# Reordering of the decay exponentials in the mixer, the dense layer-norm wait, and the router, modulation and gate work before the expert loop

A Trainium2 kernel in raw Bass, reviewed for correctness before it was run.

## The reference

~~~python
import jax, jax.numpy as jnp
from jax import lax
import numpy as np
D_MODEL = 1024
BATCH = 1
SEQ = 256
DEPTH = 2
MIX_WIDTH = D_MODEL
A_HEADS = 8
A_HEAD_DIM = 64
IDX_HEADS = 8
IDX_DIM = 64
TOPK_MAX = 256
Q_BLOCK = 128
B_HEADS = 4
B_KEY_DIM = 64
B_VAL_DIM = 128
GATE_RANK = 16
GATE_TAU = 16.0
CHUNK = 64
D_FF = 2816
N_EXPERTS = 8
TOP_K_EXPERTS = 2
MOE_BLOCK = 256
N_DENSE = (DEPTH + 1) // 2
N_MOE = DEPTH // 2
DN_ALPHA = (2 * DEPTH) ** 0.25
DN_BETA = (8 * DEPTH) ** -0.25
NORM_EPS = 1e-5
A_Q_W = A_HEADS * A_HEAD_DIM
A_K_W = A_HEAD_DIM
A_V_W = A_HEAD_DIM
I_Q_W = IDX_HEADS * IDX_DIM
I_K_W = IDX_DIM
I_W_W = IDX_HEADS
B_Q_W = B_HEADS * B_KEY_DIM
B_K_W = B_HEADS * B_KEY_DIM
B_V_W = B_HEADS * B_VAL_DIM
B_G_W = B_HEADS * B_VAL_DIM
B_A_W = GATE_RANK
SEG_WIDTHS = (A_Q_W, A_K_W, A_V_W, I_Q_W, I_K_W, I_W_W, B_Q_W, B_K_W, B_V_W, B_G_W, B_A_W)
VALUE_SEGS = (2, 8)
PROJ_WIDTH = A_Q_W + A_K_W + A_V_W + I_Q_W + I_K_W + I_W_W + B_Q_W + B_K_W + B_V_W + B_G_W + B_A_W
kernel_name = 'hybrid_dsa_gla_deepnorm_moe'
def _split_points():
    pts, acc = [], 0
    for w in SEG_WIDTHS[:-1]:
        acc += w
        pts.append(acc)
    return pts
def layer_norm(x, g, b):
    xf = x.astype(jnp.float32)
    mu = jnp.mean(xf, axis=-1, keepdims=True)
    var = jnp.mean(jnp.square(xf - mu), axis=-1, keepdims=True)
    y = (xf - mu) * lax.rsqrt(var + NORM_EPS) * g.astype(jnp.float32) + b.astype(jnp.float32)
    return y.astype(x.dtype)
def rms_norm(x, g):
    xf = x.astype(jnp.float32)
    y = xf * lax.rsqrt(jnp.mean(jnp.square(xf), axis=-1, keepdims=True) + NORM_EPS)
    return (y * g.astype(jnp.float32)).astype(x.dtype)
def alibi_slopes(n):
    return jnp.exp2(-8.0 * jnp.arange(1, n + 1, dtype=jnp.float32) / n)
def dsa_attention(q, k, v, q_idx, k_idx, w_idx):
    bsz, L = q.shape[0], q.shape[1]
    k_top = min(TOPK_MAX, L // 4)
    n_blocks = L // Q_BLOCK
    slopes = alibi_slopes(A_HEADS)
    key_pos = jnp.arange(L)
    scale = A_HEAD_DIM ** -0.5
    idx_scale = IDX_DIM ** -0.5
    k_idx_f = k_idx.astype(jnp.float32)
    gather = jax.vmap(lambda table, ids: table[ids])
    def block(i):
        t0 = i * Q_BLOCK
        qb = lax.dynamic_slice_in_dim(q, t0, Q_BLOCK, axis=1)
        qib = lax.dynamic_slice_in_dim(q_idx, t0, Q_BLOCK, axis=1)
        wib = lax.dynamic_slice_in_dim(w_idx, t0, Q_BLOCK, axis=1)
        qpos = t0 + jnp.arange(Q_BLOCK)
        s_idx = jnp.einsum('bthd,bsd->bths', qib.astype(jnp.float32), k_idx_f) * idx_scale
        scores = jnp.einsum('bth,bths->bts', wib.astype(jnp.float32), jax.nn.relu(s_idx))
        causal = key_pos[None, :] <= qpos[:, None]
        scores = jnp.where(causal[None], scores, -jnp.inf)
        _, sel = lax.top_k(scores, k_top)
        k_sel = gather(k, sel)
        v_sel = gather(v, sel)
        dist = (qpos[None, :, None] - sel).astype(jnp.float32)
        logits = jnp.einsum('bthd,btkd->bthk', qb, k_sel).astype(jnp.float32) * scale
        logits = logits - slopes[None, None, :, None] * dist[:, :, None, :]
        logits = jnp.where((dist >= 0)[:, :, None, :], logits, -jnp.inf)
        p = jax.nn.softmax(logits, axis=-1)
        return jnp.einsum('bthk,btkd->bthd', p.astype(v.dtype), v_sel)
    outs = lax.map(block, jnp.arange(n_blocks))
    return outs.transpose(1, 0, 2, 3, 4).reshape(bsz, L, A_HEADS * A_HEAD_DIM)
def gla(q, k, v, log_a):
    bsz, L = q.shape[0], q.shape[1]
    nc = L // CHUNK
    def to_chunks(z):
        return z.astype(jnp.float32).reshape(bsz, nc, CHUNK, B_HEADS, -1).transpose(1, 0, 3, 2, 4)
    qc = to_chunks(q) * (B_KEY_DIM ** -0.5)
    kc, vc, gc = to_chunks(k), to_chunks(v), to_chunks(log_a)
    tri = jnp.tril(jnp.ones((CHUNK, CHUNK), dtype=bool))
    def step(state, inp):
        qi, ki, vi, gi = inp
        b = jnp.cumsum(gi, axis=2)
        b_last = b[:, :, -1:, :]
        inter = jnp.einsum('bhtd,bhde->bhte', qi * jnp.exp(b), state)
        diff = b[:, :, :, None, :] - b[:, :, None, :, :]
        decay = jnp.exp(jnp.where(tri[None, None, :, :, None], diff, -jnp.inf))
        attn = jnp.einsum('bhtd,bhsd,bhtsd->bhts', qi, ki, decay)
        out = inter + jnp.einsum('bhts,bhse->bhte', attn, vi)
        new_state = jnp.exp(b_last)[:, :, 0, :, None] * state + \
            jnp.einsum('bhsd,bhse->bhde', ki * jnp.exp(b_last - b), vi)
        return new_state, out
    init = jnp.zeros((bsz, B_HEADS, B_KEY_DIM, B_VAL_DIM), jnp.float32)
    _, outs = lax.scan(step, init, (qc, kc, vc, gc))
    return outs.transpose(1, 0, 3, 2, 4).reshape(bsz, L, B_HEADS, B_VAL_DIM).astype(q.dtype)
def hybrid_mixer(h, w_in, w_a2, b_a, gla_g, w_out):
    bsz, L, _ = h.shape
    proj = h @ w_in
    aq, ak, av, iq, ik, iw, bq, bk, bv, bg, ba = jnp.split(proj, _split_points(), axis=-1)
    y_a = dsa_attention(
        aq.reshape(bsz, L, A_HEADS, A_HEAD_DIM), ak, av,
        iq.reshape(bsz, L, IDX_HEADS, IDX_DIM), ik, iw * (IDX_HEADS ** -0.5))
    log_a = jax.nn.log_sigmoid((ba @ w_a2 + b_a).astype(jnp.float32)) / GATE_TAU
    o = gla(bq.reshape(bsz, L, B_HEADS, B_KEY_DIM), bk.reshape(bsz, L, B_HEADS, B_KEY_DIM),
            bv.reshape(bsz, L, B_HEADS, B_VAL_DIM), log_a.reshape(bsz, L, B_HEADS, B_KEY_DIM))
    o = rms_norm(o, gla_g) * jax.nn.silu(bg.reshape(bsz, L, B_HEADS, B_VAL_DIM))
    y = jnp.concatenate([y_a, o.reshape(bsz, L, B_HEADS * B_VAL_DIM)], axis=-1)
    return y @ w_out
def swiglu(h, w_gate, w_up, w_down):
    return (jax.nn.silu(h @ w_gate) * (h @ w_up)) @ w_down
def moe_swiglu(h, w_router, b_router, we_gate, we_up, we_down):
    bsz, L, d = h.shape
    n_tok = bsz * L
    xf = h.reshape(n_tok, d)
    logits = (xf @ w_router + b_router).astype(jnp.float32)
    top_val, top_idx = lax.top_k(logits, TOP_K_EXPERTS)
    gates = jax.nn.softmax(top_val, axis=-1)
    n_assign = n_tok * TOP_K_EXPERTS
    e_flat = top_idx.reshape(-1)
    tok_flat = jnp.repeat(jnp.arange(n_tok, dtype=jnp.int32), TOP_K_EXPERTS)
    g_flat = gates.reshape(-1)
    order = jnp.argsort(e_flat)
    e_sorted = e_flat[order]
    counts = jnp.bincount(e_flat, length=N_EXPERTS)
    padded = ((counts + MOE_BLOCK - 1) // MOE_BLOCK) * MOE_BLOCK
    start = jnp.cumsum(counts) - counts
    pstart = jnp.cumsum(padded) - padded
    pend = pstart + padded
    dest = pstart[e_sorted] + (jnp.arange(n_assign) - start[e_sorted])
    n_blocks = -(-n_assign // MOE_BLOCK) + N_EXPERTS
    n_rows = n_blocks * MOE_BLOCK
    buf_tok = jnp.zeros((n_rows,), jnp.int32).at[dest].set(tok_flat[order])
    buf_gate = jnp.zeros((n_rows,), jnp.float32).at[dest].set(g_flat[order])
    blk_expert = jnp.minimum(
        jnp.searchsorted(pend, jnp.arange(n_blocks) * MOE_BLOCK, side='right'), N_EXPERTS - 1)
    def run_block(args):
        toks, gts, e = args
        y = swiglu(xf[toks], we_gate[e], we_up[e], we_down[e])
        return y * gts[:, None].astype(y.dtype)
    yb = lax.map(run_block, (buf_tok.reshape(n_blocks, MOE_BLOCK),
                             buf_gate.reshape(n_blocks, MOE_BLOCK), blk_expert))
    out = jax.ops.segment_sum(yb.reshape(n_rows, d), buf_tok, num_segments=n_tok)
    return out.reshape(bsz, L, d)
def setup_inputs(seed: int = 0) -> dict:
    key = jax.random.key(seed)
    ks = jax.random.split(key, 20)
    f32 = jnp.float32
    nrm = lambda k, shape: jax.random.normal(k, shape, f32)
    col_scale = jnp.concatenate([
        jnp.full((w,), DN_BETA if i in VALUE_SEGS else 1.0, f32) for i, w in enumerate(SEG_WIDTHS)])
    return {
        'x': nrm(ks[0], (BATCH, SEQ, D_MODEL)),
        'c': nrm(ks[1], (BATCH, D_MODEL)),
        'w_in': nrm(ks[2], (DEPTH, D_MODEL, PROJ_WIDTH)) * (D_MODEL ** -0.5) * col_scale,
        'w_a2': nrm(ks[3], (DEPTH, GATE_RANK, B_HEADS * B_KEY_DIM)) * (GATE_RANK ** -0.5),
        'b_a': 0.1 * nrm(ks[4], (DEPTH, B_HEADS * B_KEY_DIM)),
        'gla_norm_g': 1.0 + 0.1 * nrm(ks[5], (DEPTH, B_VAL_DIM)),
        'w_out': nrm(ks[6], (DEPTH, MIX_WIDTH, D_MODEL)) * (MIX_WIDTH ** -0.5) * DN_BETA,
        'w_mod': nrm(ks[7], (DEPTH, D_MODEL, 6 * D_MODEL)) * (D_MODEL ** -0.5) * 0.1,
        'b_mod': 0.01 * nrm(ks[8], (DEPTH, 6 * D_MODEL)),
        'ln_g': 1.0 + 0.1 * nrm(ks[9], (DEPTH, 2, D_MODEL)),
        'ln_b': 0.02 * nrm(ks[10], (DEPTH, 2, D_MODEL)),
        'ffn_w_gate': nrm(ks[11], (N_DENSE, D_MODEL, D_FF)) * (D_MODEL ** -0.5),
        'ffn_w_up': nrm(ks[12], (N_DENSE, D_MODEL, D_FF)) * (D_MODEL ** -0.5),
        'ffn_w_down': nrm(ks[13], (N_DENSE, D_FF, D_MODEL)) * (D_FF ** -0.5) * DN_BETA,
        'w_router': nrm(ks[14], (N_MOE, D_MODEL, N_EXPERTS)) * (D_MODEL ** -0.5),
        'b_router': 0.01 * nrm(ks[15], (N_MOE, N_EXPERTS)),
        'moe_w_gate': nrm(ks[16], (N_MOE, N_EXPERTS, D_MODEL, D_FF)) * (D_MODEL ** -0.5),
        'moe_w_up': nrm(ks[17], (N_MOE, N_EXPERTS, D_MODEL, D_FF)) * (D_MODEL ** -0.5),
        'moe_w_down': nrm(ks[18], (N_MOE, N_EXPERTS, D_FF, D_MODEL)) * (D_FF ** -0.5) * DN_BETA,
    }
def reference(x, c, w_in, w_a2, b_a, gla_norm_g, w_out, w_mod, b_mod, ln_g, ln_b,
              ffn_w_gate, ffn_w_up, ffn_w_down, w_router, b_router,
              moe_w_gate, moe_w_up, moe_w_down):
    c_act = jax.nn.silu(c)
    for l in range(DEPTH):
        mod = (c_act @ w_mod[l] + b_mod[l])[:, None, :]
        sh1, sc1, g1, sh2, sc2, g2 = jnp.split(mod, 6, axis=-1)
        h = x * (1.0 + sc1) + sh1
        y = hybrid_mixer(h, w_in[l], w_a2[l], b_a[l], gla_norm_g[l], w_out[l])
        x = layer_norm(DN_ALPHA * x + (1.0 + g1) * y, ln_g[l, 0], ln_b[l, 0])
        h = x * (1.0 + sc2) + sh2
        if l % 2 == 0:
            j = l // 2
            y = swiglu(h, ffn_w_gate[j], ffn_w_up[j], ffn_w_down[j])
        else:
            j = l // 2
            y = moe_swiglu(h, w_router[j], b_router[j], moe_w_gate[j], moe_w_up[j], moe_w_down[j])
        x = layer_norm(DN_ALPHA * x + (1.0 + g2) * y, ln_g[l, 1], ln_b[l, 1])
    return x
_drawn_inputs = setup_inputs
def setup_inputs(seed=0):
    import zlib
    import numpy as np
    out = dict(_drawn_inputs(seed))
    spreads = {}
    factors = {'b_a': 4.067, 'b_mod': 2.701, 'b_router': 21.744}
    for name, (base, spread) in spreads.items():
        noise = np.random.default_rng([zlib.crc32(name.encode()), seed]).standard_normal(out[name].shape)
        drawn = base * np.exp(spread * noise) if base else spread * noise
        out[name] = __import__('jax').numpy.asarray(drawn.astype(out[name].dtype))
    for name, factor in factors.items():
        out[name] = (out[name] * factor).astype(out[name].dtype)
    return out
~~~

## The kernel before

This version passed the check below.

Parts that the change does not touch are left out, as marked.

~~~python
from contextlib import ExitStack
import concourse.bass as bass
from concourse import mybir
F32 = mybir.dt.float32
F32R = mybir.dt.float32r
I32 = mybir.dt.int32
ALU = mybir.AluOpType
ACT = mybir.ActivationFunctionType
AX = mybir.AxisListType
P = 128
D = 1024
KT = D // P
T = 256
TT = T // P
DEPTH = 2
A_HEADS = 8
TOPK = min(256, T // 4)
B_HEADS = 4
B_DV = 128
RANK = 16
D_FF = 2816
FC = 256
STEPS = D_FF // FC
NE = 8
GATHER_AT = (7, 9)
UNITC = 256
ALPHA = (2 * DEPTH) ** 0.25
EPS = 1e-5
NEG = -1.0e30
FILL = -1.0e38
TAKEN = -3.0e38
SQ = 64 ** -0.5
BLK = 32
NBLK = P // BLK
AQ, AK, AV, IQ, IK, IW, BQ, BK, BV, BG, BA = 0, 512, 576, 640, 1152, 1216, 1224, 1480, 1736, 2248, 2760
U_IQ0, U_IQ1, U_IKW, U_AQ0, U_AQ1, U_AKV, U_BQ, U_BK, U_BA, U_BV0, U_BV1, U_BG0, U_BG1 = range(13)
W_IN_UNITS = [(IQ, 256), (IQ + 256, 256), (IK, 72), (AQ, 256), (AQ + 256, 256), (AK, 128), (BQ, 256),
              (BK, 256), (BA, RANK), (BV, 256), (BV + 256, 256), (BG, 256), (BG + 256, 256)]
NIN = len(W_IN_UNITS)
NU = NIN + D // UNITC
MOD_ROWS = [(l, a, k) for l in range(DEPTH) for a in range(0 if l else 2, 6) for k in range(KT)]
ROWS_L0 = 4 * KT
ROWS_AT_UNIT = {1: 3, 2: 3, 3: 3, 4: 3, 5: 4, 10: 3, 11: 3, 12: 3, 13: 3, 14: 4}
ROWS_STEP = 4
MOD_AT_STEP = {2 * a + 1: a for a in range(5)}
HEAD_GROUPS = [(0, range(0, 4), 128), (0, range(4, 8), 128)] + [(1, range(2 * g, 2 * g + 2), 256) for g in range(4)]
NG = len(HEAD_GROUPS)
def hybrid_decoder(nc, x, c, w_in, w_a2, b_a, gla_norm_g, w_out, w_mod, b_mod, ln_g, ln_b,
# ... lines 49 to 51 left out
    with ctx:
        top = [16640]
        def place(name, shape, dt=F32, at=None):
            size = 4
            for n in shape[1:]:
# ... lines 57 to 62 left out
        def sem(name):
            return ctx.enter_context(nc.semaphore(name))
# ... lines 65 to 187 left out
        bank = [ctx.enter_context(nc.psum_tensor(f"bank{i}", [P, 512], F32)) for i in range(8)]
# ... lines 189 to 221 left out
        def _(sp):
            for k in range(KT):
                sp.dma_start(mod_first[:, k, :], w_mod[0, k * P:(k + 1) * P, 0:2 * D]).then_inc(mod_ld[k], 16)
                if k >= KT - TT:
                    t = k - (KT - TT)
                    sp.dma_start(x_sb[:, t, :], x[0, t * P:(t + 1) * P, :]).then_inc(s["x_ld"], 16)
            def load_mod_rows(rows):
                for n in rows:
# ... lines 230 to 273 left out
            sp.wait_ge(s["yT_L"], 8)
            def load_gate_up(e, st, slot, rows_split=None):
                f = slice(st * FC, (st + 1) * FC)
                sp.dma_start(raw_g[slot][:], mg[e, :, f].rearrange("(k p) f -> p k f", p=P)).then_inc(m_ld["g"][slot], 16)
# ... lines 278 to 308 left out
            for t in range(TT):
                sp.wait_ge(s["x_ln"], 7 + t)
                sp.dma_start(out[0, t * P:(t + 1) * P, :], x_sb[:, t, :]).then_inc(s["stored"], 16)
            sp.wait_ge(s["stored"], 16 * TT)
        @block.gpsimd
        def _(pool):
# ... lines 315 to 323 left out
            pool.dma_start(wr[:], w_router[0].rearrange("(k p) e -> p k e", p=P)).then_inc(s["small_ld"], 16)
            pool.dma_start(br_row[:], b_router[0:1, :].broadcast_to([P, NE])).then_inc(s["small_ld"], 16)
            link(pool.memset(ident[:], 0.0))
            link(pool.affine_select(out=ident[:], in_=ident[:], compare_op=ALU.not_equal, fill=1.0, base=0,
# ... lines 328 to 388 left out
        def _(act):
            A = nc.scalar.activation
# ... lines 391 to 412 left out
            def evacuate(l, u):
# ... lines 414 to 416 left out
                if u in (U_IQ0, U_IQ1):
                    last = A(iqT[:, 2 * u:2 * u + 2, :], two, ACT.Copy, scale=SQ)
                elif u in (U_AQ0, U_AQ1):
                    v = u - U_AQ0
                    last = A(aqT[:, 2 * v:2 * v + 2, :], two, ACT.Copy, scale=SQ)
                elif u in (U_IKW, U_AKV):
                    act.wait_ge(s["pads"], l + 1)
# ... lines 424 to 426 left out
                    if u == U_IKW:
                        last = A(iw[:], b[:, T:T + 16].rearrange("p (t h) -> p t h", t=2), ACT.Copy, scale=8 ** -0.5)
                    else:
                        last = A(av[:], b[:, T:T + 128].rearrange("p (t h) -> p t h", t=2), ACT.Copy)
                elif u == U_BQ:
                    last = A(bqT[:], two, ACT.Copy, scale=SQ)
                elif u == U_BK:
                    last = A(bkT[:], two, ACT.Copy)
                elif u == U_BA:
                    last = A(baT[0:RANK, :], b[0:RANK, 0:T], ACT.Copy)
                elif u in (U_BV0, U_BV1):
                    v = u - U_BV0
                    last = A(bv[:, :, v * 256:v * 256 + 256], two, ACT.Copy)
# ... lines 440 to 443 left out
            def high_of_tokens(ph):
                for h in range(2):
                    act.wait_ge(s["hfull"], ph * KT + 4 * h + 4)
                    A(hT_H[:, 4 * h:4 * h + 4, :], hfull[:, 4 * h:4 * h + 4, :], ACT.Copy).then_inc(s["hT_H"], 1)
            def gate_row(ph, base=4, row=g_row):
                for h in range(2):
                    act.wait_ge(s["g_ps"], 2 * ph + h + 1)
                    A(row[:, h * 512:h * 512 + 512], bank[base + h][:], ACT.Copy).then_inc(s["g_row"], 1)
            def mixer(l):
# ... lines 453 to 455 left out
                for u in range(NIN):
# ... lines 457 to 460 left out
                            act.wait_ge(s["idx_ps"], l * NG + k + 1)
                            if k >= 2:
                                act.wait_ge(s["idxacc"], l * NG + k - 1)
                            A(relu[k % 2][:], bank[k % 4][:], ACT.Relu).then_inc(s["relu"], 1)
                    if u == U_BV0:
                        act.wait_ge(s["z_ps"], l + 1)
                        for pr in range(2):
                            last = A(dec0[:, pr, :], bank[0][:, pr * T:(pr + 1) * T], ACT.Abs,
                                     bias=cols[:, 104 + 2 * l + pr:105 + 2 * l + pr])
                        link(last)
                        link(A(dec0[:], dec0[:], ACT.Exp, scale=-1.0))
                        A(dec0[:], dec0[:], ACT.Ln, bias=1.0).then_inc(s["az"], 1)
                act.wait_ge(s["decay"], l + 1)
                A(dec0[:], dec0[:], ACT.Exp).then_inc(s["qe"], 1)
                for pr in range(2):
                    A(kx[:, pr, :], bT[:, pr, 0:P], ACT.Exp, scale=-1.0, bias=bT[:, pr, P - 1:P])
                    A(dec1[:, pr, 0:P], bT[:, pr, P:T], ACT.Exp, bias=nb127[:, pr:pr + 1]).then_inc(s["kx_e"], 1)
                for pr in range(2):
                    act.wait_ge(s["kfac_rd"], 2 * l + pr + 1)
                    A(kfac[:, pr], kfac[:, pr], ACT.Exp).then_inc(s["ke"], 1)
                act.wait_ge(s["at_ps"], 3 * l + 3)
                A(at_sb[:, 2, :], bank[2][:], ACT.Copy).then_inc(s["at_sb"], 1)
                for t in range(TT):
                    act.wait_ge(s["o_ps"], l * TT + t + 1)
                    ob = bank[3] if t == 0 else bank[0]
                    for h in range(B_HEADS):
                        last = A(relu[t][:, h * B_DV:(h + 1) * B_DV], ob[:, h * B_DV:(h + 1) * B_DV], ACT.Square,
                                 accum_out=ssq[:, t, h:h + 1])
                    last.then_inc(s["ssq"], 1)
                for t in range(TT):
                    act.wait_ge(s["nmax"], l * TT + t + 1)
                    for h in range(A_HEADS):
                        last = A(prob[t][:, h, :], prob[t][:, h, :], ACT.Exp, bias=nmax[:, t, h:h + 1],
                                 accum_out=rsum[:, t, h:h + 1])
                    last.then_inc(s["pexp"], 1)
# ... lines 496 to 503 left out
                for u in range(NIN + 2, NU):
                    conv_unit(l, u)
                    if u == NIN + 2:
                        gate_row(2 * l, 0)
            mixer(0)
            def dense_conv_gu(q):
# ... lines 510 to 513 left out
                else:
                    act.wait_ge(s["f_gu"], 2 * (q - 1))
                for i, (k, raw) in enumerate((("g", raw_g), ("u", raw_u))):
                    act.wait_ge(f_ld[k][q % 2], 16 * (q // 2 + 1))
                    A(gu_H[q % 2][:, :, i * FC:(i + 1) * FC], raw[q % 2][:], ACT.Copy).then_inc(s["f_guH"], 1)
            dense_conv_gu(0)
            gate_row(1)
            high_of_tokens(1)
            for q in range(STEPS + 1):
# ... lines 523 to 529 left out
                if q >= 1:
                    act.wait_ge(f_ld["d"][(q - 1) % 2], 16 * ((q - 1) // 2 + 1))
                    for j in range(2):
                        if q >= 2:
                            act.wait_ge(s["f_d"], 4 * (q - 1))
                        A(d_H[:, j, :], raw_d[(q - 1) % 2][:, j, :], ACT.Copy).then_inc(s["f_dH"], 1)
                    act.wait_ge(s["f_t"], 2 * (q - 1) + 2)
                    if q >= 2:
                        act.wait_ge(s["f_d"], 4 * (q - 1))
                    A(hidT_H[:, 1], bank[7][:, 0:256].rearrange("p (a t) -> p a t", a=2), ACT.Copy).then_inc(s["f_tH"], 1)
                if q < STEPS:
# ... lines 541 to 545 left out
                    if q >= 1:
                        act.wait_ge(s["f_d"], 4 * (q - 1) + 2)
                    A(hidT_H[:, 0], bank[4][:, 0:256].rearrange("p (a t) -> p a t", a=2), ACT.Copy).then_inc(s["f_tH"], 1)
            mixer(1)
            def moe_conv_gu(q, it2):
                if q:
                    act.wait_ge(s["m_gu"], it2 * (2 * STEPS) + q)
                for i, (k, raw) in enumerate((("g", raw_g), ("u", raw_u))):
                    act.wait_ge(m_ld[k][q % 2], it2 * (16 * STEPS) + 16 * (q // 2 + 1))
                    A(gu_H[q % 2][:, :, i * FC:(i + 1) * FC], raw[q % 2][:], ACT.Copy).then_inc(s["m_guH"], 1)
            act.wait_ge(s["x_ln"], 6)
            act.wait_ge(s["proj"], 2 * NU)
            moe_conv_gu(0, 0)
            gate_row(3, 1, gate3_row)
            act.wait_ge(s["lg8"], 1)
            A(v2[:, 3, :], v2[:, 2, :], ACT.Exp).then_inc(s["expd"], 1)
            for t in range(TT):
                act.wait_ge(s["xmod"], t + 1)
                A(xH[t][:], ycat[:, t, :], ACT.Copy).then_inc(s["xsplit"], 1)
            def high_gathered(E, b, dst):
                act.wait_ge(s["xg_ps"], E * 2 + (b + 1))
                A(dst[:, 4 * b:4 * b + 4, :], bank[5][:].rearrange("p (k n) -> p k n", k=4), ACT.Copy).then_inc(s["xg_H"], 1)
            def expert_rows(count):
                act.wait_ge(s["m_d"], count)
                for h in range(2):
                    A(yH[:, h * 512:h * 512 + 512], bank[2 + h][:], ACT.Copy).then_inc(s["m_yH"], 1)
            for b in range(2):
                high_gathered(0, b, xgH[0])
            act.wait_ge(s["npass"], 1)
            npass = act.value_load(npass_i[0:1, 0:1], min_val=1, max_val=2)
            with act.Fori(0, npass) as ps:
                with act.Fori(0, NE // 2) as pair:
                    it2 = ps * (NE // 2) + pair
                    for par in range(2):
                        E = it2 * 2 + par
                        for st in range(STEPS):
# ... lines 582 to 589 left out
                            if st in GATHER_AT:
                                high_gathered(E + 1, GATHER_AT.index(st), xgH[1 - par])
            end2 = npass * (NE // 2)
            moe_act_down(act, -1, end2)
            expert_rows(end2 * (4 * STEPS) + 4)
        @block.tensor
        def _(pe):
            mm = nc.tensor.matmul
            def transposed_tokens(src, signal):
                for b in range(4):
# ... lines 600 to 604 left out
                    last.then_inc(s[signal], 1)
            def gate_row(ph, diag, base=4):
                pe.wait_ge(s["gdiag"], ph + 1)
                for h in range(2):
                    mm(bank[base + h][:], ones[:, 0:P], diag[:, h * 512:(h + 1) * 512], start=True, stop=True)\
                        .then_inc(s["g_ps"], 1)
            pe.wait_ge(s["const"], 1)
# ... lines 612 to 614 left out
            pe.wait_ge(s["x_ld"], 32)
            transposed_tokens(x_sb, "xT_ps")
            def sum_chunk(acc, o):
                for k in range(KT):
                    last = mm(o[:, k:k + 1], acc[:, k * P:(k + 1) * P], ones[:, 0:1], start=True, stop=True)
                return last
            pe.wait_ge(s["mod_sum"], 1)
            sum_chunk(ycat[:, 0, :], bank[6][:, 0:KT])
            sum_chunk(ycat[:, 1, :], bank[6][:, KT:2 * KT]).then_inc(s["mod_ps"], 1)
            def project(l, u):
                pe.wait_ge(s["wL"], l * NU + u + 1)
# ... lines 626 to 639 left out
                if l == 0 and u == U_BA:
                    for a in (2, 3):
                        pe.wait_ge(s["row_rd"], (a - 1) * KT)
                        sum_chunk(mod_acc[a % 2], b[:, T + a * KT:T + (a + 1) * KT]).then_inc(s["mod_ps"], 1)
                WH, WL = gu_H0[:, :, base:base + 256], gu_L0[:, :, base:base + 256]
                if u in (U_BV0, U_BV1, U_BG0, U_BG1) or u >= NIN:
# ... lines 646 to 672 left out
            def mixer(l):
# ... lines 674 to 739 left out
                if l == 0:
                    pe.wait_ge(s["lg_sb"], NG)
                    for a in (4, 5):
                        pe.wait_ge(s["row_rd"], (a - 1) * KT)
                        sum_chunk(mod_acc[a % 2], bank[5][:, a * KT:(a + 1) * KT]).then_inc(s["mod_ps"], 1)
                pe.wait_ge(s["ycat"], l + 1)
                transposed_tokens(ycat, "yT_ps")
                for u in range(NIN, NU):
                    project(l, u)
                    if u == NIN:
                        gate_row(2 * l, prob0[:].rearrange("p h t -> p (h t)"), 0)
            def gate_up(b, sH, sL, buf):
                for kt in range(KT):
# ... lines 753 to 758 left out
            def down(t, j, y, first, last_of_all):
                for h in range(2):
                    cc = slice(h * 512, (h + 1) * 512)
                    last = mm3(y[h][:], hidT_H[:, t, j, :], hidT_L[:, t, j, :], d_H[:, j, cc], d_L[:, j, cc],
                               first, last_of_all)
                return last
            mixer(0)
            pe.wait_ge(s["x_ln"], 2)
            transposed_tokens(x_sb, "xT_ps")
            gate_row(1, ycat[:, 0, :])
            pe.wait_ge(s["hT_L"], 4)
            pe.wait_ge(s["g_row"], 4)
            ybank = [[bank[2], bank[3]], [bank[5], bank[6]]]
            for q in range(STEPS + 1):
# ... lines 773 to 785 left out
                if q >= 1:
                    for t in range(2):
                        pe.wait_ge(s["f_tL"], 2 * p + 1 + t)
                        for j in range(2):
                            pe.wait_ge(s["f_dL"], 2 * p + j + 1)
                            down(t, j, ybank[t], p == 0 and j == 0, p == STEPS - 1 and j == 1).then_inc(s["f_d"], 1)
                if q < STEPS:
                    pe.wait_ge(s["f_hid"], 2 * q + 1)
                    if q in MOD_AT_STEP:
                        a = MOD_AT_STEP[q]
                        pe.wait_ge(s["row_rd"], ROWS_L0 + (a + 1) * KT)
                        pe.wait_ge(s["f_tL"], 2 * q)
                        sum_chunk(mod_acc[a % 2], bank[4][:, T:T + KT]).then_inc(s["mod_ps"], 1)
                    hidden_transposes(0, bank[4]).then_inc(s["f_t"], 1)
            pe.wait_ge(s["row_rd"], len(MOD_ROWS))
            sum_chunk(mod_acc[1], bank[4][:, T:T + KT]).then_inc(s["mod_ps"], 1)
            mixer(1)
            pe.wait_ge(s["x_ln"], 6)
            transposed_tokens(x_sb, "xT_ps")
            pe.wait_ge(s["hfull"], 4 * KT)
            pe.wait_ge(s["small_ld"], 32)
            for t in range(TT):
                for kt in range(KT):
                    last = mm(bank[7][:, t * NE:(t + 1) * NE], hfull[:, kt, t * P:(t + 1) * P], wr[:, kt, :],
                              start=(kt == 0), stop=(kt == KT - 1))
            last.then_inc(s["rt_ps"], 1)
            pe.wait_ge(s["sel"], 1)
            sel = rt[8]
            mm(bank[7][:, 16:24], upper[:], sel[:, 0, :], start=True, stop=True)
            mm(bank[7][:, 24:32], ones[:, 0:P], sel[:, 0, :], start=True, stop=False).then_inc(s["m_gu"], 1)
            mm(bank[7][:, 24:32], upper[:], sel[:, 1, :], start=False, stop=True).then_inc(s["m_t"], 1)
            mm(bank[7][:, 32:40], ones[:, 0:P], sel[:, 0, :], start=True, stop=False)
            mm(bank[7][:, 32:40], ones[:, 0:P], sel[:, 1, :], start=False, stop=True).then_inc(s["rank_ps"], 1)
            def gather(b):
                for i in range(4):
                    kt = 4 * b + i
                    for o, part in ((bank[5], xH), (bank[6], xL)):
                        for t in range(TT):
                            last = mm(o[:, i * P:(i + 1) * P], part[t][:, kt * P:(kt + 1) * P], one_G[:, t, :],
                                      start=(t == 0), stop=(t == TT - 1))
                last.then_inc(s["xg_ps"], 1)
            def scatter(i):
                t, h = i // 2, i % 2
                b = (5, 6, 7, 5)[i]
                tok, cc = slice(t * P, (t + 1) * P), slice(h * 512, (h + 1) * 512)
                mm(bank[b][:], one_S[:, tok], yH[:, cc], start=True, stop=False)
                mm(bank[b][:], one_S[:, tok], yL[:, cc], start=False, stop=True).then_inc(s["m_sc"], 1)
            pe.wait_ge(s["rdiag"], 2)
            for i, b in enumerate((4, 5, 6, 3)):
                mm(bank[b][:], ones[:, 0:P], ycat[:, i // 2, (i % 2) * 512:(i % 2 + 1) * 512], start=True, stop=True)\
                    .then_inc(s["r_ps"], 1)
            gate_row(3, mod_acc[0], 1)
            pe.wait_ge(s["G"], 2)
            pe.wait_ge(s["xsplit"], 2)
            pe.wait_ge(s["xsplitL"], 2)
            gather(0)
            pe.wait_ge(s["xg_H"], 1)
            pe.wait_ge(s["xg_L"], 1)
            gather(1)
            pe.wait_ge(s["zeros"], 1)
            pe.wait_ge(s["g_row"], 2 * DEPTH * 2)
            for b in (2, 3):
                mm(bank[b][:], hidT_H[:, 0, 0, :], d_H[:, 0, 0:512], start=True, stop=False)
            npass = pe.value_load(npass_i[0:1, 0:1], min_val=1, max_val=2)
            def moe_down(q, st, it2):
# ... lines 851 to 859 left out
            with pe.Fori(0, npass) as ps:
                with pe.Fori(0, NE // 2) as pair:
                    it2 = ps * (NE // 2) + pair
                    for par in range(2):
                        E = it2 * 2 + par
# ... lines 865 to 912 left out
        def _(dve):
            V = nc.vector
# ... lines 915 to 944 left out
            def gate_diag(ph, diag):
                g = modT[:, 48 * (ph // 2) + 16 + 24 * (ph % 2):48 * (ph // 2) + 24 + 24 * (ph % 2)]
                V.tensor_tensor(diag.rearrange("p (k t) -> p k t", k=KT), ident[:].unsqueeze(1).broadcast_to([P, KT, P]),
                                g.unsqueeze(2).broadcast_to([P, KT, P]), ALU.mult).then_inc(s["gdiag"], 1)
            def modulate(ph):
                base = 48 * (ph // 2) + 24 * (ph % 2)
                for kt in range(KT):
                    dve.wait_ge(s["xT_ps"], 4 * ph + kt // 2 + 1)
                    V.tensor_scalar(hfull[:, kt, :], bank[kt // 2][:, (kt % 2) * T:(kt % 2 + 1) * T],
                                    modT[:, base + 8 + kt:base + 9 + kt], modT[:, base + kt:base + kt + 1],
                                    ALU.mult, ALU.add).then_inc(s["hfull"], 1)
            def low_of_tokens(ph):
                for h in range(2):
# ... lines 958 to 990 left out
            def layer_norm(ph, terms):
# ... lines 992 to 1001 left out
                for t in range(TT):
# ... lines 1003 to 1006 left out
                    link(V.tensor_tensor(ycat[:, t, :], ycat[:, t, :], lng_row[:], ALU.mult))
                    V.tensor_tensor(x_sb[:, t, :], ycat[:, t, :], lnb_row[:], ALU.add).then_inc(s["x_ln"], 1)
            def indexer(l):
                for k, (t, heads, keys) in enumerate(HEAD_GROUPS):
# ... lines 1011 to 1025 left out
            def select(t):
# ... lines 1027 to 1030 left out
                link(V.tensor_tensor(dsel[t][:], score[t][:], dist[:, P:T] if t == 0 else dist[:], ALU.add))
            def decay(l):
                dve.wait_ge(s["z_ps"], l + 1)
                dve.wait_ge(s["az"], l + 1)
# ... lines 1035 to 1046 left out
                V.tensor_tensor(dec0[:].rearrange("p a (j b) -> p (a j) b", b=BLK), blocks,
                                mid.broadcast_to([P, 2 * T // BLK, BLK]), ALU.subtract).then_inc(s["decay"], 1)
                for pr in range(2):
                    b = bT[:, pr, :].rearrange("p (a n) -> p a n", a=2)
                    r = bT[:, pr, :].rearrange("p (a j b) -> p a j b", a=2, b=BLK)[:, :, :, BLK // 2:BLK // 2 + 1]
                    link(V.tensor_tensor(kfac[:, pr], r.broadcast_to([P, 2, NBLK, P]),
                                         b.unsqueeze(2).broadcast_to([P, 2, NBLK, P]), ALU.subtract))
                    V.tensor_scalar(kfac[:, pr], kfac[:, pr], 40.0, None, ALU.min).then_inc(s["kfac_rd"], 1)
            def decay_products(l):
                dve.wait_ge(s["evac"], l * NIN + U_BK + 1)
                dve.wait_ge(s["pads"], l + 1)
                dve.wait_ge(s["qe"], l + 1)
                dve.wait_ge(s["kx_e"], 2 * l + 2)
                for h in range(2):
                    p = slice(64 * h, 64 * h + 64)
# ... lines 1062 to 1064 left out
                for pr in range(2):
                    dve.wait_ge(s["ke"], 2 * l + pr + 1)
                    k = bkT[:, pr, :].rearrange("p (a n) -> p a n", a=2).unsqueeze(2).broadcast_to([P, 2, NBLK, P])
                    last = V.tensor_tensor(kfac[:, pr], kfac[:, pr], k, ALU.mult)
                last.then_inc(s["gla_in"], 1)
            def mixer(l):
# ... lines 1071 to 1097 left out
                for k, (t, heads, keys) in enumerate(HEAD_GROUPS):
# ... lines 1099 to 1104 left out
                    if k in (1, NG - 1):
                        dve.wait_ge(s["lg_sb"], l * NG + k + 1)
                        V.tensor_reduce(nmax[:, t, :], prob[t][:], AX.X, ALU.max, negate=True).then_inc(s["nmax"], 1)
                dve.wait_ge(s["evac"], l * NIN + NIN)
                dve.wait_ge(s["wa2_ld"], 32 * (l + 1))
# ... lines 1110 to 1120 left out
                for t in range(TT):
                    dve.wait_ge(s["pv_ps"], l * TT + t + 1)
                    link(V.reciprocal(rinv[:, t, :], rsum[:, t, :]))
                    last = V.tensor_tensor(ycat[:, t, 0:512].rearrange("p (h e) -> p h e", h=A_HEADS),
                                           bank[6 + t][:].rearrange("p (h e) -> p h e", h=A_HEADS),
                                           rinv[:, t, :].unsqueeze(2).broadcast_to([P, A_HEADS, 64]), ALU.mult)
                last.then_inc(s["ycat"], 1)
                if l == 0:
                    dve.wait_ge(s["mod_ps"], 5)
# ... lines 1130 to 1140 left out
                def terms(t):
                    for v in range(4):
                        if t == 0:
                            dve.wait_ge(s["proj"], l * NU + NIN + v + 1)
                        cc = slice(v * 256, (v + 1) * 256)
                        last = V.tensor_tensor(ycat[:, t, cc], bank[4 + v][:, t * 256:(t + 1) * 256], g_row[:, cc], ALU.mult)
                    link(last)
                layer_norm(ph, terms)
            mixer(0)
            def dense_low_gu(q):
                for i, raw in enumerate((raw_g, raw_u)):
                    cc = slice(i * FC, (i + 1) * FC)
                    dve.wait_ge(s["f_guH"], 2 * q + i + 1)
                    V.tensor_tensor(gu_L[q % 2][:, :, cc], raw[q % 2][:], gu_H[q % 2][:, :, cc].bitcast(F32), ALU.subtract)\
                        .then_inc(s["f_guL"], 1)
            gate_diag(1, ycat[:, 0, :])
            dense_low_gu(0)
            modulate(1)
            low_of_tokens(1)
            condition_rows(step_rows(-1))
# ... lines 1161 to 1177 left out
                if q < STEPS:
                    dve.wait_ge(s["f_silu"], 2 * q + 2)
                    if q >= 1:
                        dve.wait_ge(s["f_t"], 2 * p + 2)
                    V.tensor_tensor(hid[:, 1, :], silu_g[:, 1, :], bank[1][:, FC:2 * FC], ALU.mult).then_inc(s["f_hid"], 1)
                    condition_rows(step_rows(q))
                    dve.wait_ge(s["f_tH"], 2 * q + 1)
                    if q in MOD_AT_STEP:
                        conditioning(1, MOD_AT_STEP[q], bank[4][:, T:T + KT]).then_inc(s["modT"], 1)
                    V.tensor_tensor(hidT_L[:, 0], bank[4][:, 0:256].rearrange("p (a t) -> p a t", a=2),
                                    hidT_H[:, 0].bitcast(F32), ALU.subtract).then_inc(s["f_tL"], 1)
            def dense_terms(t):
                if t == 0:
                    dve.wait_ge(s["f_d"], 4 * STEPS)
                for h in range(2):
                    cc = slice(h * 512, (h + 1) * 512)
                    last = V.tensor_tensor(ycat[:, t, cc], bank[(2, 5)[t] + h][:], g_row[:, cc], ALU.mult)
                link(last)
            layer_norm(1, dense_terms)
            dve.wait_ge(s["mod_ps"], 11)
            conditioning(1, 5, bank[4][:, T:T + KT]).then_inc(s["modT"], 1)
            mixer(1)
            V.memset(tick[:, 0:1], 0.0).then_inc(s["m_guL"], 4)
            V.memset(tick[:, 1:2], 0.0).then_inc(s["m_dL"], 4)
            V.memset(tick[:, 2:3], 0.0).then_inc(s["m_hid"], 2)
            V.memset(tick[:, 3:4], 0.0).then_inc(s["m_tL"], 1)
            V.memset(tick[:, 5:6], 0.0).then_inc(s["m_S"], 1)
            modulate(3)
            def diagonal(c0, out_ap):
                return V.tensor_tensor(out_ap.rearrange("p (k t) -> p k t", k=KT), ident[:].unsqueeze(1).broadcast_to([P, KT, P]),
                                       modT[:, c0:c0 + KT].unsqueeze(2).broadcast_to([P, KT, P]), ALU.mult)
            for t, a in enumerate((4, 3)):
                diagonal(48 + 8 * a, ycat[:, t, :]).then_inc(s["rdiag"], 1)
            gate_diag(3, mod_acc[0][:])
            dve.wait_ge(s["rt_ps"], 1)
            dve.wait_ge(s["small_ld"], 32)
            lg, cand, oh1, lg2, oh2, tmp, gate = rt[0], rt[1], rt[2], rt[3], rt[4], rt[5], rt[6]
            rank, sel, rank_m = rt[7], rt[8], rt[9]
            def wide(v):
                return v.unsqueeze(2).broadcast_to([P, TT, NE])
            rev = rev8[:].unsqueeze(1).broadcast_to([P, TT, NE])
            link(V.tensor_tensor(lg[:], bank[7][:, 0:16].rearrange("p (t e) -> p t e", t=2),
                                 br_row[:].unsqueeze(1).broadcast_to([P, TT, NE]), ALU.add))
            def first_highest(src, value, mark):
                link(V.tensor_reduce(value, src[:], AX.X, ALU.max))
                link(V.tensor_tensor(cand[:], src[:], wide(value), ALU.is_equal))
                link(V.tensor_tensor(cand[:], cand[:], rev, ALU.mult))
                link(V.tensor_reduce(v2[:, 5, :], cand[:], AX.X, ALU.max))
                link(V.tensor_tensor(mark[:], cand[:], wide(v2[:, 5, :]), ALU.is_equal))
            first_highest(lg, v2[:, 0, :], oh1)
            link(V.scalar_tensor_tensor(out=lg2[:], in0=oh1[:], scalar=FILL, in1=lg[:], op0=ALU.mult, op1=ALU.add))
            first_highest(lg2, v2[:, 1, :], oh2)
            V.tensor_tensor(sel[:], oh1[:], oh2[:], ALU.add).then_inc(s["sel"], 1)
            V.tensor_tensor(v2[:, 2, :], v2[:, 1, :], v2[:, 0, :], ALU.subtract).then_inc(s["lg8"], 1)
            dve.wait_ge(s["expd"], 1)
            link(V.tensor_scalar(v2[:, 4, :], v2[:, 3, :], 1.0, None, ALU.add))
            link(V.reciprocal(v2[:, 0, :], v2[:, 4, :]))
            link(V.tensor_tensor(v2[:, 1, :], v2[:, 3, :], v2[:, 0, :], ALU.mult))
            V.tensor_tensor(tmp[:], oh1[:], wide(v2[:, 0, :]), ALU.mult)
            link(V.tensor_tensor(gate[:], oh2[:], wide(v2[:, 1, :]), ALU.mult))
            link(V.memset(gate_tab[:], 0.0))
            for p in range(2):
                last = V.tensor_tensor(gate_tab[:, :, 1 + p * NE:1 + (p + 1) * NE], gate[:], tmp[:], ALU.add)
            dve.wait_ge(s["sel"], 1)
            dve.wait_ge(s["rank_ps"], 1)
            link(V.tensor_scalar(rank[:], bank[7][:, 16:32].rearrange("p (t e) -> p t e", t=2), 1.0, None, ALU.add))
            link(V.tensor_tensor(rank_m[:], rank[:], sel[:], ALU.mult))
            link(V.memset(rank_tab[:], -1.0))
            V.tensor_scalar(rank_tab[:, :, 0:NE], rank_m[:], -1.0, None, ALU.add)
            link(V.tensor_scalar(rank_tab[:, :, NE:2 * NE], rank_m[:], -1.0 - P, None, ALU.add))
            link(V.tensor_reduce(npass_f[:, 0:1], bank[7][:, 32:40], AX.X, ALU.max))
            link(V.tensor_scalar(npass_f[:, 1:2], npass_f[:, 0:1], float(P), 1.0, ALU.is_gt, ALU.add))
            V.tensor_copy(npass_i[:], npass_f[:, 1:2]).then_inc(s["npass"], 1)
            def one_hot(col):
                for t in range(TT):
                    V.tensor_scalar(one_G[:, t, :], slot_id[:], rank_tab[:, t, col], None, ALU.is_equal).then_inc(s["G"], 1)
            one_hot(slice(0, 1))
            dve.wait_ge(s["r_ps"], 4)
            for t in range(TT):
                for i, b in enumerate((4, 5)):
                    cc = slice(i * 512, (i + 1) * 512)
                    last = V.tensor_tensor(ycat[:, t, cc], x_sb[:, t, cc], bank[b][:], ALU.mult)
                link(last)
                for i, b in enumerate((6, 3)):
                    cc = slice(i * 512, (i + 1) * 512)
                    last = V.tensor_tensor(ycat[:, t, cc], ycat[:, t, cc], bank[b][:], ALU.add)
                last.then_inc(s["xmod"], 1)
            for t in range(TT):
                dve.wait_ge(s["xsplit"], t + 1)
                last = V.tensor_tensor(xL[t][:], ycat[:, t, :], xH[t][:].bitcast(F32), ALU.subtract)
                last.then_inc(s["xsplitL"], 1)
            dve.wait_ge(s["xsplitL"], 2)
            V.memset(ycat[:], 0.0).then_inc(s["m_acc"], 4)
            def moe_low_gu(q, it2):
                for i, raw in enumerate((raw_g, raw_u)):
                    cc = slice(i * FC, (i + 1) * FC)
                    dve.wait_ge(s["m_guH"], it2 * (4 * STEPS) + (2 * q + i + 1))
                    V.tensor_tensor(gu_L[q % 2][:, :, cc], raw[q % 2][:], gu_H[q % 2][:, :, cc].bitcast(F32), ALU.subtract)\
                        .then_inc(s["m_guL"], 1)
            def low_gathered(E, b, dst):
                dve.wait_ge(s["xg_ps"], E * 2 + (b + 1))
                V.tensor_copy(dst[:, 4 * b:4 * b + 4, :], bank[6][:].rearrange("p (k n) -> p k n", k=4)).then_inc(s["xg_L"], 1)
            def moe_low_down(q, it2):
                for j in range(2):
# ... lines 1282 to 1287 left out
            def expert_rows(E):
                for h in range(2):
                    dve.wait_ge(s["m_yH"], E * 2 + (h + 1))
                    cc = slice(h * 512, (h + 1) * 512)
                    V.tensor_tensor(yL[:, cc], bank[2 + h][:], yH[:, cc].bitcast(F32), ALU.subtract).then_inc(s["m_yL"], 1)
            def accumulate(E, quarters):
                for i in quarters:
                    t, h = i // 2, i % 2
                    a = ycat[:, t, h * 512:(h + 1) * 512]
                    dve.wait_ge(s["m_sc"], E * 4 + (i + 1))
                    if i == 0:
                        dve.wait_ge(s["m_acc"], E * 4 + 4)
                    V.scalar_tensor_tensor(out=a, in0=bank[(5, 6, 7, 5)[i]][:], scalar=gate_tab[:, t, bass.ds(E, 1)],
                                           in1=a, op0=ALU.mult, op1=ALU.add).then_inc(s["m_acc"], 1)
            moe_low_gu(0, 0)
            for b in range(2):
# ... lines 1304 to 1306 left out
            with dve.Fori(0, npass) as ps:
                with dve.Fori(0, NE // 2) as pair:
                    it2 = ps * (NE // 2) + pair
                    for par in range(2):
                        E = it2 * 2 + par
# ... lines 1312 to 1341 left out
_INS = ["x", "c", "w_in", "w_a2", "b_a", "gla_norm_g", "w_out", "w_mod", "b_mod", "ln_g", "ln_b",
        "ffn_w_gate", "ffn_w_up", "ffn_w_down", "w_router", "b_router", "moe_w_gate", "moe_w_up", "moe_w_down"]
_OUTS = [((1, T, D), "float32")]
def kernel(**inputs):
# ... lines 1346 to 1350 left out
    for name in _INS:
        a = np.ascontiguousarray(inputs[name])
        arrays[f"in_{name}_dram"] = a
        args.append(nc.dram_tensor(f"in_{name}_dram", a.shape, mybir.dt.from_np(a.dtype), kind="ExternalInput").ap())
    for i, (shape, dtype) in enumerate(_OUTS):
        args.append(nc.dram_tensor(f"out_{i}_dram", shape, mybir.dt.from_np(np.dtype(dtype)), kind="ExternalOutput").ap())
# ... lines 1357 to 1360 left out
~~~

## The change

The change shortens stalls between phases without altering the arithmetic. ScalarE computes the GLA decay exponentials right after unit `U_BV1` instead of after all input units. The dense layer norm starts its first token half as soon as that half's down-projection is complete. Before the expert loop, the diagonals and their broadcast matmuls run ahead of the router, the modulated tokens are split while the ranks are computed, and the gate softmax moves behind them.

~~~diff
--- before.py
+++ after.py
@@ -469,16 +469,17 @@
                                      bias=cols[:, 104 + 2 * l + pr:105 + 2 * l + pr])
                         link(last)
                         link(A(dec0[:], dec0[:], ACT.Exp, scale=-1.0))
                         A(dec0[:], dec0[:], ACT.Ln, bias=1.0).then_inc(s["az"], 1)
-                act.wait_ge(s["decay"], l + 1)
-                A(dec0[:], dec0[:], ACT.Exp).then_inc(s["qe"], 1)
-                for pr in range(2):
-                    A(kx[:, pr, :], bT[:, pr, 0:P], ACT.Exp, scale=-1.0, bias=bT[:, pr, P - 1:P])
-                    A(dec1[:, pr, 0:P], bT[:, pr, P:T], ACT.Exp, bias=nb127[:, pr:pr + 1]).then_inc(s["kx_e"], 1)
-                for pr in range(2):
-                    act.wait_ge(s["kfac_rd"], 2 * l + pr + 1)
-                    A(kfac[:, pr], kfac[:, pr], ACT.Exp).then_inc(s["ke"], 1)
+                    if u == U_BV1:
+                        act.wait_ge(s["decay"], l + 1)
+                        A(dec0[:], dec0[:], ACT.Exp).then_inc(s["qe"], 1)
+                        for pr in range(2):
+                            A(kx[:, pr, :], bT[:, pr, 0:P], ACT.Exp, scale=-1.0, bias=bT[:, pr, P - 1:P])
+                            A(dec1[:, pr, 0:P], bT[:, pr, P:T], ACT.Exp, bias=nb127[:, pr:pr + 1]).then_inc(s["kx_e"], 1)
+                        for pr in range(2):
+                            act.wait_ge(s["kfac_rd"], 2 * l + pr + 1)
+                            A(kfac[:, pr], kfac[:, pr], ACT.Exp).then_inc(s["ke"], 1)
                 act.wait_ge(s["at_ps"], 3 * l + 3)
                 A(at_sb[:, 2, :], bank[2][:], ACT.Copy).then_inc(s["at_sb"], 1)
                 for t in range(TT):
                     act.wait_ge(s["o_ps"], l * TT + t + 1)
@@ -556,13 +557,13 @@
             act.wait_ge(s["x_ln"], 6)
             act.wait_ge(s["proj"], 2 * NU)
             moe_conv_gu(0, 0)
             gate_row(3, 1, gate3_row)
-            act.wait_ge(s["lg8"], 1)
-            A(v2[:, 3, :], v2[:, 2, :], ACT.Exp).then_inc(s["expd"], 1)
             for t in range(TT):
                 act.wait_ge(s["xmod"], t + 1)
                 A(xH[t][:], ycat[:, t, :], ACT.Copy).then_inc(s["xsplit"], 1)
+            act.wait_ge(s["lg8"], 1)
+            A(v2[:, 3, :], v2[:, 2, :], ACT.Exp).then_inc(s["expd"], 1)
             def high_gathered(E, b, dst):
                 act.wait_ge(s["xg_ps"], E * 2 + (b + 1))
                 A(dst[:, 4 * b:4 * b + 4, :], bank[5][:].rearrange("p (k n) -> p k n", k=4), ACT.Copy).then_inc(s["xg_H"], 1)
             def expert_rows(count):
@@ -801,15 +802,21 @@
             sum_chunk(mod_acc[1], bank[4][:, T:T + KT]).then_inc(s["mod_ps"], 1)
             mixer(1)
             pe.wait_ge(s["x_ln"], 6)
             transposed_tokens(x_sb, "xT_ps")
-            pe.wait_ge(s["hfull"], 4 * KT)
+            pe.wait_ge(s["rdiag"], 2)
+            for i, b in enumerate((4, 5, 6, 3)):
+                if i == 3:
+                    pe.wait_ge(s["hfull"], 4 * KT)
+                mm(bank[b][:], ones[:, 0:P], ycat[:, i // 2, (i % 2) * 512:(i % 2 + 1) * 512], start=True, stop=True)\
+                    .then_inc(s["r_ps"], 1)
             pe.wait_ge(s["small_ld"], 32)
             for t in range(TT):
                 for kt in range(KT):
                     last = mm(bank[7][:, t * NE:(t + 1) * NE], hfull[:, kt, t * P:(t + 1) * P], wr[:, kt, :],
                               start=(kt == 0), stop=(kt == KT - 1))
             last.then_inc(s["rt_ps"], 1)
+            gate_row(3, mod_acc[0], 1)
             pe.wait_ge(s["sel"], 1)
             sel = rt[8]
             mm(bank[7][:, 16:24], upper[:], sel[:, 0, :], start=True, stop=True)
             mm(bank[7][:, 24:32], ones[:, 0:P], sel[:, 0, :], start=True, stop=False).then_inc(s["m_gu"], 1)
@@ -829,13 +836,8 @@
                 b = (5, 6, 7, 5)[i]
                 tok, cc = slice(t * P, (t + 1) * P), slice(h * 512, (h + 1) * 512)
                 mm(bank[b][:], one_S[:, tok], yH[:, cc], start=True, stop=False)
                 mm(bank[b][:], one_S[:, tok], yL[:, cc], start=False, stop=True).then_inc(s["m_sc"], 1)
-            pe.wait_ge(s["rdiag"], 2)
-            for i, b in enumerate((4, 5, 6, 3)):
-                mm(bank[b][:], ones[:, 0:P], ycat[:, i // 2, (i % 2) * 512:(i % 2 + 1) * 512], start=True, stop=True)\
-                    .then_inc(s["r_ps"], 1)
-            gate_row(3, mod_acc[0], 1)
             pe.wait_ge(s["G"], 2)
             pe.wait_ge(s["xsplit"], 2)
             pe.wait_ge(s["xsplitL"], 2)
             gather(0)
@@ -1186,10 +1188,9 @@
                         conditioning(1, MOD_AT_STEP[q], bank[4][:, T:T + KT]).then_inc(s["modT"], 1)
                     V.tensor_tensor(hidT_L[:, 0], bank[4][:, 0:256].rearrange("p (a t) -> p a t", a=2),
                                     hidT_H[:, 0].bitcast(F32), ALU.subtract).then_inc(s["f_tL"], 1)
             def dense_terms(t):
-                if t == 0:
-                    dve.wait_ge(s["f_d"], 4 * STEPS)
+                dve.wait_ge(s["f_d"], 4 * STEPS - (2 if t == 0 else 0))
                 for h in range(2):
                     cc = slice(h * 512, (h + 1) * 512)
                     last = V.tensor_tensor(ycat[:, t, cc], bank[(2, 5)[t] + h][:], g_row[:, cc], ALU.mult)
                 link(last)
@@ -1201,15 +1202,15 @@
             V.memset(tick[:, 1:2], 0.0).then_inc(s["m_dL"], 4)
             V.memset(tick[:, 2:3], 0.0).then_inc(s["m_hid"], 2)
             V.memset(tick[:, 3:4], 0.0).then_inc(s["m_tL"], 1)
             V.memset(tick[:, 5:6], 0.0).then_inc(s["m_S"], 1)
-            modulate(3)
             def diagonal(c0, out_ap):
                 return V.tensor_tensor(out_ap.rearrange("p (k t) -> p k t", k=KT), ident[:].unsqueeze(1).broadcast_to([P, KT, P]),
                                        modT[:, c0:c0 + KT].unsqueeze(2).broadcast_to([P, KT, P]), ALU.mult)
             for t, a in enumerate((4, 3)):
                 diagonal(48 + 8 * a, ycat[:, t, :]).then_inc(s["rdiag"], 1)
             gate_diag(3, mod_acc[0][:])
+            modulate(3)
             dve.wait_ge(s["rt_ps"], 1)
             dve.wait_ge(s["small_ld"], 32)
             lg, cand, oh1, lg2, oh2, tmp, gate = rt[0], rt[1], rt[2], rt[3], rt[4], rt[5], rt[6]
             rank, sel, rank_m = rt[7], rt[8], rt[9]
@@ -1228,17 +1229,18 @@
             link(V.scalar_tensor_tensor(out=lg2[:], in0=oh1[:], scalar=FILL, in1=lg[:], op0=ALU.mult, op1=ALU.add))
             first_highest(lg2, v2[:, 1, :], oh2)
             V.tensor_tensor(sel[:], oh1[:], oh2[:], ALU.add).then_inc(s["sel"], 1)
             V.tensor_tensor(v2[:, 2, :], v2[:, 1, :], v2[:, 0, :], ALU.subtract).then_inc(s["lg8"], 1)
-            dve.wait_ge(s["expd"], 1)
-            link(V.tensor_scalar(v2[:, 4, :], v2[:, 3, :], 1.0, None, ALU.add))
-            link(V.reciprocal(v2[:, 0, :], v2[:, 4, :]))
-            link(V.tensor_tensor(v2[:, 1, :], v2[:, 3, :], v2[:, 0, :], ALU.mult))
-            V.tensor_tensor(tmp[:], oh1[:], wide(v2[:, 0, :]), ALU.mult)
-            link(V.tensor_tensor(gate[:], oh2[:], wide(v2[:, 1, :]), ALU.mult))
-            link(V.memset(gate_tab[:], 0.0))
-            for p in range(2):
-                last = V.tensor_tensor(gate_tab[:, :, 1 + p * NE:1 + (p + 1) * NE], gate[:], tmp[:], ALU.add)
+            dve.wait_ge(s["r_ps"], 4)
+            for t in range(TT):
+                for i, b in enumerate((4, 5)):
+                    cc = slice(i * 512, (i + 1) * 512)
+                    last = V.tensor_tensor(ycat[:, t, cc], x_sb[:, t, cc], bank[b][:], ALU.mult)
+                link(last)
+                for i, b in enumerate((6, 3)):
+                    cc = slice(i * 512, (i + 1) * 512)
+                    last = V.tensor_tensor(ycat[:, t, cc], ycat[:, t, cc], bank[b][:], ALU.add)
+                last.then_inc(s["xmod"], 1)
             dve.wait_ge(s["sel"], 1)
             dve.wait_ge(s["rank_ps"], 1)
             link(V.tensor_scalar(rank[:], bank[7][:, 16:32].rearrange("p (t e) -> p t e", t=2), 1.0, None, ALU.add))
             link(V.tensor_tensor(rank_m[:], rank[:], sel[:], ALU.mult))
@@ -1251,22 +1253,21 @@
             def one_hot(col):
                 for t in range(TT):
                     V.tensor_scalar(one_G[:, t, :], slot_id[:], rank_tab[:, t, col], None, ALU.is_equal).then_inc(s["G"], 1)
             one_hot(slice(0, 1))
-            dve.wait_ge(s["r_ps"], 4)
-            for t in range(TT):
-                for i, b in enumerate((4, 5)):
-                    cc = slice(i * 512, (i + 1) * 512)
-                    last = V.tensor_tensor(ycat[:, t, cc], x_sb[:, t, cc], bank[b][:], ALU.mult)
-                link(last)
-                for i, b in enumerate((6, 3)):
-                    cc = slice(i * 512, (i + 1) * 512)
-                    last = V.tensor_tensor(ycat[:, t, cc], ycat[:, t, cc], bank[b][:], ALU.add)
-                last.then_inc(s["xmod"], 1)
             for t in range(TT):
                 dve.wait_ge(s["xsplit"], t + 1)
                 last = V.tensor_tensor(xL[t][:], ycat[:, t, :], xH[t][:].bitcast(F32), ALU.subtract)
                 last.then_inc(s["xsplitL"], 1)
+            dve.wait_ge(s["expd"], 1)
+            link(V.tensor_scalar(v2[:, 4, :], v2[:, 3, :], 1.0, None, ALU.add))
+            link(V.reciprocal(v2[:, 0, :], v2[:, 4, :]))
+            link(V.tensor_tensor(v2[:, 1, :], v2[:, 3, :], v2[:, 0, :], ALU.mult))
+            V.tensor_tensor(tmp[:], oh1[:], wide(v2[:, 0, :]), ALU.mult)
+            link(V.tensor_tensor(gate[:], oh2[:], wide(v2[:, 1, :]), ALU.mult))
+            link(V.memset(gate_tab[:], 0.0))
+            for p in range(2):
+                last = V.tensor_tensor(gate_tab[:, :, 1 + p * NE:1 + (p + 1) * NE], gate[:], tmp[:], ALU.add)
             dve.wait_ge(s["xsplitL"], 2)
             V.memset(ycat[:], 0.0).then_inc(s["m_acc"], 4)
             def moe_low_gu(q, it2):
                 for i, raw in enumerate((raw_g, raw_u)):
~~~

## The check

The check is the build for the chip, then a run in the instruction-level simulator with its race detector on. The run must end, and the outputs must be finite and agree with the reference within bounds. The ways it can end:

A. it passes
B. a data race: two accesses to the same memory (SBUF, PSUM or DRAM) that nothing orders, a PSUM bank conflict among them
C. a semaphore race: a wait that different increments can meet, or an increment or clear that is not ordered with a wait and can change what the wait sees
D. deadlock or hang: instructions wait on each other for ever, whether the build finds the cycle, the simulator stops, or the run times out
E. NaN or inf turns up in an output or on the way
F. wrong values: finite, but they differ from the reference by more than the check allows
G. a read of memory that was never written or still holds another tile's data, or an access out of bounds
H. the build refuses the kernel: no space, an operand or instruction that the hardware rules do not allow, or a check of the builder such as low-precision accumulation
I. the chip stops the program with an error

## The review, before the run

**MoE prologue, PE side.** The R matmuls now write banks 4, 5 and 6 right after the transposes.
- The last readers of those banks were the layer-norm `terms`. They are closed by `pe.wait_ge(s["x_ln"], 6)`.
- Bank 3 is still read by `modulate(3)` for kt 6 and 7. The `hfull` wait for `4 * KT` stands before i == 3, so it is safe.
- `gate_row(3, mod_acc[0], 1)` writes banks 1 and 2 after that same wait. It needs `gdiag` 4, which DVE now gives before `modulate(3)`.
- `gather(0)` reuses banks 5 and 6 only after `xsplitL` 2, hence after the DVE reads for `xmod`.

**Cycles in the prologue.** DVE issues rdiag, gdiag, hfull, then waits for `rt_ps`. It then issues sel and lg8, waits for r_ps, issues xmod, and waits for rank_ps, xsplit and expd.
- PE supplies r_ps, rt_ps and g_ps before it waits for sel.
- ACT takes g_ps, then xmod, then lg8. No cycle appears.

**Gate table.** `gate_tab` is now written just before the memset of `ycat`. `accumulate` waits for `m_acc` at E*4+4, which that later DVE instruction raises, so the table is complete. `v2[:, 0, :]` is rewritten only after `expd`, which follows `lg8`.

**xH and xL.** They are written after `xmod`, which follows `sel` and therefore the router matmuls. Moving R ahead of the router does not let them overtake the router's reads of `hfull`.

**Dense wait.** PE raises `f_d` in the order t0j0, t0j1, t1j0, t1j1. Thus `4 * STEPS - 2` = 42 means banks 2 and 3 are final, while PE may still write banks 5 and 6. t = 1 waits for 44. No bank is shared.

**Mixer exponentials.** `decay` covers `bT` and `nb127`, and `kfac_rd` covers `kfac`. `decay_products` waits for evac, pads, qe, kx_e and ke explicitly.
- The open point is where DVE calls `decay(l)`, which is hidden. If it came after DVE had consumed a weight unit that ACT converts after `U_BV1`, the two would block each other. Hidden aliases of `kx` and `dec1` carry a smaller risk.

**Least trusted place: the diagonals written to `ycat`.** `layer_norm(2)` ends, for t = 1, with `V.tensor_tensor(x_sb[:, t, :], ycat[:, t, :], lnb_row[:], ALU.add).then_inc(s["x_ln"], 1)`. This reads `ycat[:, 1, :]` and is not linked.
- Before the change, `modulate(3)` followed and waited for `xT_ps` 13 and up. PE raises that only after `x_ln` 6, so the read was known to be finished before `diagonal` wrote `ycat`.
- Now only five `tick` memsets and the t = 0 diagonal stand between. All of them increment and none waits. `diagonal(48 + 8 * a, ycat[:, t, :])` for t = 1 therefore overwrites 1024 columns that an earlier DVE instruction reads, with no semaphore between the two.
- The t = 0 half is covered, because the `link` in the t = 1 trip of the layer norm retires the t = 0 add. The existing `gate_diag(1, ycat[:, 0, :])` after `mixer(0)` uses exactly that half.

The code itself treats such a write-after-read on one engine as needing a wait. `dve.wait_ge(s["xsplitL"], 2)` before `V.memset(ycat[:], 0.0)` waits on DVE's own counter, and its only use is to retire DVE's reads of `ycat`. The Trainium skill's page "VectorE: DVE Perf Modes" says the drain between DVE operations is no data-visibility fence. It measured read-after-write, so silicon may well give right values here; an ordering-based detector would still report the pair. A wait for `x_ln` 6 on DVE before the diagonals would close it.

**Numerics.** Operands and formulas are unchanged.

Chances: A 27%, B 57%, C 2%, D 9%, E 1%, F 2%, G 1%, H 1%, I 0%.

Forecast: B

## The result

The version failed with a data race.

~~~text
RaceCondition: Single-core race (core 0)
WRITE(ycat_53) without proper synchronization with prior op READ(ycat_53) which is DVE instruction #556, but this WRITE is only synchronized with DVE instructions through #555.
Prior Instruction I-8548 : DVE TensorTensor wait:S[s_dve_chain]>=149 out=[dt.float32@x_sb_49_set+1024:[[2048, 128], [1, 1024]]] in=[dt.float32@ycat_53_set+1024:[[2048, 128], [1, 1024]], dt.float32@lnb_row_56_set:[[1024, 128], [1, 1024]]] op=AluOpType.add  update:S[s_x_ln]++1
Current Instruction I-8555 : DVE TensorTensor out=[dt.float32@ycat_53_set+1024:[[2048, 128], [1, 1024]]] in=[dt.float32@ident_61_set:[[128, 128], [0, 8], [1, 128]], dt.float32@modT_72_set+72:[[96, 128], [1, 8], [0, 128]]] op=AluOpType.mult  update:S[s_rdiag]++1
~~~

## The repair

A later version passed the same check. Against the failing version:

~~~diff
--- before.py
+++ after.py
@@ -1200,18 +1200,19 @@
             mixer(1)
             V.memset(tick[:, 0:1], 0.0).then_inc(s["m_guL"], 4)
             V.memset(tick[:, 1:2], 0.0).then_inc(s["m_dL"], 4)
             V.memset(tick[:, 2:3], 0.0).then_inc(s["m_hid"], 2)
             V.memset(tick[:, 3:4], 0.0).then_inc(s["m_tL"], 1)
             V.memset(tick[:, 5:6], 0.0).then_inc(s["m_S"], 1)
             def diagonal(c0, out_ap):
                 return V.tensor_tensor(out_ap.rearrange("p (k t) -> p k t", k=KT), ident[:].unsqueeze(1).broadcast_to([P, KT, P]),
                                        modT[:, c0:c0 + KT].unsqueeze(2).broadcast_to([P, KT, P]), ALU.mult)
+            dve.wait_ge(s["x_ln"], 6)
             for t, a in enumerate((4, 3)):
                 diagonal(48 + 8 * a, ycat[:, t, :]).then_inc(s["rdiag"], 1)
             gate_diag(3, mod_acc[0][:])
             modulate(3)
             dve.wait_ge(s["rt_ps"], 1)
             dve.wait_ge(s["small_ld"], 32)
             lg, cand, oh1, lg2, oh2, tmp, gate = rt[0], rt[1], rt[2], rt[3], rt[4], rt[5], rt[6]
             rank, sel, rank_m = rt[7], rt[8], rt[9]
             def wide(v):
~~~

## Why

**The two instructions.** `mixer(1)` ends on DVE with `layer_norm(2)`. The last instruction of its t = 1 trip is `V.tensor_tensor(x_sb[:, t, :], ycat[:, t, :], lnb_row[:], ALU.add).then_inc(s["x_ln"], 1)`. It reads `ycat[:, 1, :]` and is not wrapped in `link`. The message shows it as I-8548, with input `ycat_53_set+1024`, and calls it DVE instruction #556.

The failing version then writes the same 1024 columns with `diagonal(48 + 8 * a, ycat[:, t, :]).then_inc(s["rdiag"], 1)`. For t = 1 the value of a is 3, so the `modT` columns start at 48 + 24 = 72. The message shows exactly that: I-8555 reads `modT_72_set+72` and writes `ycat_53_set+1024`. Between the two stand five `tick` memsets and the t = 0 diagonal, six instructions, which agrees with the numbers 8548 and 8555.

**Why nothing orders them.** I-8548 waits for `s_dve_chain` at 149. The message says the write is synchronised with DVE instructions only through #555, the one before the read, so that wait carries DVE's knowledge no further. I-8548 raises `x_ln`, but in the failing code DVE waits on nothing between it and the write. Two DVE instructions without a wait or an explicit drain between them do not count as ordered.

The t = 0 diagonal is not the one reported. The t = 0 add comes before the linked instructions of the t = 1 trip, so the chain already covers it.

**What the change removed.** Before, `modulate(3)` stood ahead of the diagonals. Its first wait is `dve.wait_ge(s["xT_ps"], 4 * ph + kt // 2 + 1)`, which is 13 for ph = 3 and kt = 0. PE raises `xT_ps` that far only in the `transposed_tokens(x_sb, "xT_ps")` that follows `pe.wait_ge(s["x_ln"], 6)`. The increment that brings `x_ln` to 6 is the one on the t = 1 add itself. The path from DVE through PE back to DVE therefore proved the read finished. Moving `modulate(3)` below the diagonals and `gate_diag(3, mod_acc[0][:])` dropped that path.

**The repair.** The one added line, `dve.wait_ge(s["x_ln"], 6)`, stands before the loop over the diagonals. Each phase's layer norm raises `x_ln` by two, so ph = 2 gives 5 and 6. The value 6 can be met only when the t = 1 add has completed. This is a real ordering on completion and not a mask for the checker. It also keeps the new order, and before the diagonals DVE waits for its own add and not for PE's transposes.

**What has nothing to do with it.** The repaired version keeps every other edit, these among them, and passes:
- the exponentials moved under `if u == U_BV1:`;
- the dense wait of 42 and then 44 on `f_d`;
- the R matmuls placed ahead of the router;
- `gate_row(3, mod_acc[0], 1)` placed ahead of the `sel` wait;
- the later gate softmax and `gate_tab`.

**What is not settled.** The body of `link` is left out, so its exact wait is known only from the `s_dve_chain` field in the message. The check stopped at this pair, so the values the failing version would have produced are not shown.

## On a chip

Harm on a chip is not shown. The Trainium skill's page "VectorE: DVE Perf Modes" says the drain does not make a same-engine read-after-write safe, but its measurements do not cover a write after a read, and one intervening DVE operation removed the stale read it measured. Here six DVE instructions stand between the read and the write, so silicon may well give right values; what the code lacks is a guarantee.

## The review in hindsight

The review named the fault, the pair of instructions and the letter. The deciding step was to ask what the moved `modulate(3)` had been doing besides its arithmetic: "PE raises that only after `x_ln` 6, so the read was known to be finished before `diagonal` wrote `ycat`." It then listed what remained between the two, "five `tick` memsets and the t = 0 diagonal", and found no wait among them.

It also separated the halves correctly. It saw that the `link` in the t = 1 trip covers the t = 0 add, so that only the t = 1 diagonal is exposed, and the message reports that one alone. The fix it proposed, a wait for `x_ln` 6 on DVE before the diagonals, is the line the repair adds.

Its support was well chosen. The kernel's own `dve.wait_ge(s["xsplitL"], 2)` before `V.memset(ycat[:], 0.0)` shows that a write after a read on one engine is treated as needing a wait. The deadlock it left open turned on the hidden place of `decay(l)`, and the passing repair keeps that edit. There is no real flaw to name.

## What to carry to other kernels

When a block is moved on one engine, list the waits inside it and ask which earlier accesses of that same engine they had retired, often by way of another engine's semaphore. Whatever now runs ahead of the block has lost that ordering unless another wait still supplies it, as the chain does here for the t = 0 diagonal. A buffer that DVE overwrites after DVE itself last read it still needs a completion wait or an explicit drain in between under this race detector, and one cheap form is a wait on the counter that the last reader itself raises, at a value that cannot be met before that reader's increment.
